# A change to a kernel

A Trainium2 kernel in Tile. Each change is traced through the code before it is run; then its result is given, and at the end why.

## The inputs

From the reference program:

~~~python
D_MODEL = 1024
BATCH = 1
SEQ = 2048
DEPTH = 1
CTX_LEN = 256
GRID_W = 64
ATT_HEADS = 8
ATT_KV_HEADS = 2
ATT_GROUP = ATT_HEADS // ATT_KV_HEADS
ATT_HEAD_DIM = 64
ATT_WIDTH = ATT_HEADS * ATT_HEAD_DIM
ATT_KV_WIDTH = ATT_KV_HEADS * ATT_HEAD_DIM
AXIS_DIM = ATT_HEAD_DIM // 2
ROPE_THETA = 10000.0
Q_BLOCK = 128
HG_HEADS = 4
HG_HEAD_DIM = 128
HG_WIDTH = HG_HEADS * HG_HEAD_DIM
MIX_WIDTH = ATT_WIDTH + HG_WIDTH
CHUNK = 64
D_FF = ((8 * D_MODEL // 3 + 255) // 256) * 256
EPS = 1e-6
IN_SIZES = (ATT_WIDTH, ATT_KV_WIDTH, ATT_KV_WIDTH, HG_WIDTH, HG_WIDTH, HG_WIDTH, HG_WIDTH, HG_WIDTH)
IN_COLS = sum(IN_SIZES)
IN_SPLIT_IDX = tuple(int(v) for v in np.cumsum(IN_SIZES)[:-1])
kernel_name = "hymba_gqa_hgrn2_prefix_dit_block"
_drawn_inputs = setup_inputs
def setup_inputs(seed: int = 0) -> dict:
    key = jax.random.key(seed)
    ks = jax.random.split(key, 17)
    nrm = lambda k, shape, s: jax.random.normal(k, shape, jnp.float32) * s
    return {
        "x": nrm(ks[0], (BATCH, SEQ, D_MODEL), 1.0),
        "c": nrm(ks[1], (BATCH, D_MODEL), 1.0),
        "ctx": nrm(ks[2], (BATCH, CTX_LEN, D_MODEL), 1.0),
        "c_ctx": nrm(ks[3], (D_MODEL,), 1.0),
        "w_mod": nrm(ks[4], (DEPTH, D_MODEL, 6 * D_MODEL), 0.5 * D_MODEL ** -0.5),
        "b_mod": nrm(ks[5], (DEPTH, 6 * D_MODEL), 0.02),
        "g_norm1": 1.0 + nrm(ks[6], (DEPTH, D_MODEL), 0.02),
        "w_in": nrm(ks[7], (DEPTH, D_MODEL, IN_COLS), D_MODEL ** -0.5),
        "g_q": 1.0 + nrm(ks[8], (DEPTH, ATT_HEAD_DIM), 0.02),
        "g_k": 1.0 + nrm(ks[9], (DEPTH, ATT_HEAD_DIM), 0.02),
        "lb_raw": nrm(ks[10], (DEPTH + 1, 2, HG_WIDTH), 0.5),
        "g_hg": 1.0 + nrm(ks[11], (DEPTH, HG_HEAD_DIM), 0.02),
        "w_out": nrm(ks[12], (DEPTH, MIX_WIDTH, D_MODEL), MIX_WIDTH ** -0.5),
        "g_norm2": 1.0 + nrm(ks[13], (DEPTH, D_MODEL), 0.02),
        "w_gu": nrm(ks[14], (DEPTH, D_MODEL, 2 * D_FF), D_MODEL ** -0.5),
        "w_down": nrm(ks[15], (DEPTH, D_FF, D_MODEL), D_FF ** -0.5),
        "g_final": 1.0 + nrm(ks[16], (D_MODEL,), 0.02),
    }
def setup_inputs(seed=0):
    import zlib
    import numpy as np
    out = dict(_drawn_inputs(seed))
    spreads = {}
    factors = {'ctx': 8.0,
     'c_ctx': 7.014,
     'g_norm1': 8.0,
     'g_q': 8.0,
     'g_k': 8.0,
     'lb_raw': 8.0,
     'g_hg': 8.0,
     'g_norm2': 8.0,
     'g_final': 2.861}
    for name, (base, spread) in spreads.items():
        noise = np.random.default_rng([zlib.crc32(name.encode()), seed]).standard_normal(out[name].shape)
        drawn = base * np.exp(spread * noise) if base else spread * noise
        out[name] = __import__('jax').numpy.asarray(drawn.astype(out[name].dtype))
    for name, factor in factors.items():
        out[name] = (out[name] * factor).astype(out[name].dtype)
    return out
~~~

## The kernel

This version passes the check below. Parts that the changes do not touch are left out, as marked.

~~~python
from contextlib import ExitStack
import numpy as np
import concourse.bass as bass
import concourse.tile as tile
from concourse import mybir
from concourse._compat import with_exitstack
F32 = mybir.dt.float32
F32R = mybir.dt.float32r
I32 = mybir.dt.int32
AF = mybir.ActivationFunctionType
ALU = mybir.AluOpType
AX = mybir.AxisListType
P = 128
D = 1024
KT = D // P
T = 2048
NC_TOK = 256
NTOK = T + NC_TOK
DFF = 2816
NFF = DFF // P
# ... lines 21 to 27 left out
SP = 1
# ... lines 29 to 41 left out
LEFT = ("A11", "A12", "A22", "S1", "S2", "S3", "S4")
RIGHT = ("T1", "T2", "T3", "T4")
# ... lines 44 to 53 left out
def block_kernel(ctx: ExitStack, tc: tile.TileContext, a: dict, out: bass.AP, dbg=None):
    nc = tc.nc
    PSUM = bass.MemoryType.PSUM
    f32v = lambda t: t.bitcast(F32)
    def pool(stack, name, bufs=1, space=None, side=None):
        kw = dict(name=name, bufs=bufs, reuse_waits="tile", side=side)
        if space is not None:
            kw["space"] = space
        return stack.enter_context(tc.tile_pool(**kw))
# ... lines 63 to 79 left out
    NHF = NFF // 2
    s_hid = [{n: dram(f"s_hid{j}{n}", [NHF, P, 512]) for n in LEFT} for j in range(2)]
    s_wt = {n: dram(f"s_w{n}", [NHF, P, 512]) for n in RIGHT}
# ... lines 83 to 105 left out
    def columns(sp, ps, name, srcs, dst, tag="rw"):
        n = sum(v.shape[0] for v in srcs)
        rw = sp.tile([P, 512], F32, tag=tag, name=f"rw_{name}", **({"bufs": QE} if tag == "qe" else {}))[:32, :P]
# ... lines 109 to 112 left out
        pt = ps.tile([P, 512], F32, tag="t", name=f"pt_{name}")
        nc.tensor.transpose(pt[:, :n], rw[:n], ident[:n, :n])
        nc.vector.tensor_copy(dst, pt[:, :n])
    with ExitStack() as st:
# ... lines 117 to 126 left out
        columns(sm, ps_t, "b", [a["b_mod"][0, :2 * D].rearrange("(k p) -> k p", p=P)], bcol)
# ... lines 128 to 160 left out
        lr = sm.tile([P, 2, 8], F32, name="lr", bufs=1)
        columns(sm, ps_t, "lb", [a["lb_raw"][l].rearrange("d (h p) -> (d h) p", p=P) for l in range(2)],
                lr.rearrange("p a k -> p (a k)"))
        lm = sm.tile([P, 8], F32, name="lm", bufs=1)
        nc.vector.tensor_tensor(lm, lr[:, 0, :], lr[:, 1, :], op=ALU.max)
        for l in range(2):
            nc.vector.tensor_tensor(lr[:, l, :], lr[:, l, :], lm, op=ALU.subtract)
        nc.scalar.activation(lr, lr, AF.Exp)
        nc.vector.tensor_tensor(lm, lr[:, 0, :], lr[:, 1, :], op=ALU.add)
        nc.vector.reciprocal(lm, lm)
        for l in range(2):
            nc.vector.tensor_tensor(lbc[:, l, :], lr[:, l, :], lm, op=ALU.mult)
    with ExitStack() as st:
        pool(st, "rowpad", side="right").tile([P, 96], F32, name="rowpad")
        wst_p = pool(st, "wst", 1, side="right")
        w_pools = [pool(st, "wA", 1), pool(st, "wB", 1, side="right")]
# ... lines 177 to 183 left out
        xp = ExitStack()
        xpp = pool(xp, "xp", 4, side="right")
        xp2 = pool(xp, "xp2", 1, side="right")
        ps_mm = pool(st, "ps_mm", 4, PSUM)
        nchunk = [0]
        def load_w(pieces):
# ... lines 190 to 193 left out
            for c0, n in pieces:
                nc.sync.dma_start(ws[:, :, o:o + n],
                                  a["w_in"][0, :, c0:c0 + n].rearrange("(k p) c -> p k c", p=P))
# ... lines 197 to 210 left out
        with ExitStack() as p1:
            ps_x = pool(p1, "ps_x", 4, PSUM)
            xh = pool(p1, "xh", 2)
            for gr in list(range(1, NTOK // 256)) + [0]:
                if gr == 0:
                    xp.close()
                    hTc = pool(st, "hTc", side="right")
                    hT[0] = [hTc.tile([P, KT, 256], F32R, name=f"hT{w}0") for w in "hl"]
                    xp2 = pool(p1, "xp3", 2, side="right")
# ... lines 220 to 223 left out
                for j in range(2):
                    xt = (xpp if gr else xp2).tile([P, D], F32, tag="xt", name=f"xt{gr}_{j}")
                    nc.sync.dma_start(xt, src[j * P:(j + 1) * P, :])
                    if gr:
                        jk = xp2.tile([P, D], F32, tag="jk", name=f"jk{gr}_{j}")
# ... lines 229 to 232 left out
                    rs = rstd_from(sm, ss, D, 1, f"x{gr}_{j}")
# ... lines 234 to 240 left out
                for kk in range(KT // 2):
                    pt = ps_x.tile([P, 512], F32, tag="t", name=f"xT{gr}_{kk}")
                    for i in range(2):
                        for j, xt in enumerate(xs):
                            k = 2 * kk + i
                            nc.tensor.transpose(pt[:, i * 256 + j * P:i * 256 + (j + 1) * P],
                                                xt[:, k * P:(k + 1) * P], ident)
                    hh = xh.tile([P, 512], F32, tag="h", name=f"h{gr}_{kk}")
                    for i in range(2):
                        k = 2 * kk + i
                        cs = slice(i * 256, (i + 1) * 256)
                        if kk == 1:
                            nc.scalar.activation(hh[:, cs], pt[:, cs], AF.Identity,
                                                 scale=modc[:, mo, k:k + 1], bias=modc[:, mo + 1, k:k + 1])
                        else:
                            nc.vector.tensor_scalar(hh[:, cs], pt[:, cs], modc[:, mo, k:k + 1],
# ... lines 257 to 262 left out
        evF = pool(st, "evF", 1, side="right")
        qp = pool(st, "qp", 1, side="right")
# ... lines 265 to 291 left out
        def mm_cols(pm, w, b, c0):
            n = sizes[b]
            for k in range(KT):
                for i, (wi, hi) in enumerate(((0, 0), (0, 1), (1, 0))):
                    nc.tensor.matmul(pm[:, :n], w[wi][:, k, c0:c0 + P], hT[b][hi][:, k, :],
                                     start=(k == 0 and i == 0), stop=(k == KT - 1 and i == 2))
        def mm_rows(pm, w, b, j):
            for k in range(KT):
                for i, (wi, hi) in enumerate(((0, 0), (1, 0), (0, 1))):
# ... lines 301 to 313 left out
        def jobs_f(h, w):
            t0 = 0
            for b, n in enumerate(sizes):
# ... lines 317 to 328 left out
        def tiles_of(ctx_too):
            t = 0
            for b, n in enumerate(sizes):
# ... lines 332 to 371 left out
        def qk_side(t, c):
# ... lines 373 to 409 left out
            if isq:
# ... lines 411 to 415 left out
                pt = ps_q.tile([P, 512], F32R, tag="pq", name=f"p{name}")
                for i in range(4):
                    half, pr = i // 2, i % 2
                    o = (1 - half) * n + pr * P
                    nc.tensor.transpose(pt[:, i * P:(i + 1) * P], sk[:, o:o + P], identr)
                nc.scalar.activation(sk, f32v(pt), AF.Copy)
# ... lines 422 to 425 left out
            else:
# ... lines 427 to 432 left out
                pt = ps_q.tile([P, 512], F32R, tag="pq", name=f"p{name}")
                for g in range(2):
                    nc.tensor.transpose(pt[:, g * P:(g + 1) * P], sk[:, g].rearrange("p a d -> p (a d)"),
                                        identr)
                nc.scalar.activation(sf[:, :256], f32v(pt[:, :256]), AF.Copy)
# ... lines 438 to 440 left out
        def first_maxima():
            k0, kq = (w_pools[(len(steps) - 2) % 2].tile([P, KT, 256], F32R, tag=t, name=f"early{t}")
# ... lines 443 to 474 left out
        side = []
# ... lines 476 to 478 left out
        def pump(n):
            if mqueue and next(mqueue[0], 0) == 0:
                mqueue.pop(0)
            since[0] += 1
            if side and len(active) < n and since[0] >= SP:
                active.append(side.pop(0))
                since[0] = 0
            for gen in list(active):
                if next(gen, 0) == 0:
                    active.remove(gen)
        ones_of = lambda c0: [(c0, 256)]
        steps = [None, None,
# ... lines 491 to 493 left out
        steps += [(jobs_f, h, [(C_FF + h * P, P), (C_FB + h * P, P)]) for h in range(NH)]
        steps += [(jobs_i, c, ones_of(C_I + c * 256)) for c in range(2)]
        mods = list(range(8, 24))
        kv, hq = jobs_kv(0, first[0]), jobs_hq(0, first[1])
        for b in range(4):
            for gen, n in ((kv, 4 if b < 3 else 6), (hq, 2)):
                if b == 3 and gen is hq:
                    next(kv, 0)
                    w = load_w(steps[2][2])
                for _ in range(n):
                    next(gen)
        next(hq, 0)
        side += [qk_side(t, None) for t in range(NTOK // P)]
        order = ExitStack()
        order.enter_context(tc.manual_schedule(engines={mybir.EngineType.PE}))
        for i in range(2, len(steps)):
            f, c, _ = steps[i]
            wn = None
            if i in (3, 4):
                side += [qk_side(t + 2, c0) for t in range(NCH) for c0 in (i - 3,)]
# ... lines 514 to 516 left out
            if i == len(steps) - 2:
# ... lines 518 to 522 left out
            if i == len(steps) - 1:
                early = first_maxima()
            for n, _ in enumerate(f(c, w)):
                if i == len(steps) - 1 and n > 2:
                    next(early, 0)
                if n == 1 and i + 1 < len(steps):
                    wn = load_w(steps[i + 1][2])
# ... lines 530 to 534 left out
        while side or active or mqueue:
            pump(PUMP)
        order.close()
    with ExitStack() as st:
        kvp = pool(st, "kvp", 1, side="right")
        qpl = pool(st, "qpl", 1, side="right")
        sm = pool(st, "sma", 3, side="right")
        pp = pool(st, "pp", 6, side="right")
        op = pool(st, "op", 1, side="right")
        ps_st = pool(st, "ps_st", 3, PSUM, side="right")
        ps_av = pool(st, "ps_av", 1, PSUM, side="right")
        hst = ExitStack()
# ... lines 547 to 554 left out
        class Unit:
# ... lines 556 to 562 left out
            def load(self):
                h, u, n = self.h, self.u, self.n
                self.F = up.tile([P, 512, 2], F32, tag="F", name=f"F{h}{u}", bufs=1)
                nc.sync.dma_start(self.F[:, :n, :].rearrange("p t d -> p (t d)"),
                                  s_f[h][:, self.t0 * 2:(self.t0 + n) * 2])
                if u:
                    self.q = up.tile([P, 512], F32, tag="q", name=f"q{h}{u}", bufs=1)
                    nc.sync.dma_start(self.q, s_hq[h][:, (u - 1) * 512:u * 512])
            def prepare(self):
                h, u, n, F = self.h, self.u, self.n, self.F
                M = up.tile([P, 512], F32, tag="M", name=f"M{h}{u}_0", bufs=4)
                C = up.tile([P, 512], F32, tag="C", name=f"C{h}{u}_0", bufs=4)
                pair = "p (j s) -> p j s"
                nc.scalar.activation(M[:, :n].rearrange(pair, s=2), strided(F[:], 0, [[4, n // 2], [3, 2]]),
                                     AF.Identity, scale=-1.0, bias=1.0)
                nc.scalar.activation(C[:, :n].rearrange(pair, s=2), strided(F[:], 1, [[4, n // 2], [1, 2]]),
                                     AF.Identity, scale=-1.0, bias=1.0)
                self.M, self.C, self.T = M, C, F
                if u:
                    self.A = kp.tile([P, 512], F32, tag="A", name=f"A{h}{u}", bufs=6)
                    self.Q = kp.tile([P, 2, 512], F32, tag="Q", name=f"Q{h}{u}", bufs=6)
                    self.kk = up.tile([P, 512], F32, tag="o", name=f"kk{h}{u}", bufs=2)
                    nc.gpsimd.tensor_tensor(self.kk, M, C, op=ALU.add)
                    for d in range(2):
                        getattr(nc, QI).tensor_tensor(self.Q[:, 1 - d, :], self.q, F[:, :, d], op=ALU.mult)
            def diagonal(self):
# ... lines 589 to 592 left out
                nc.scalar.activation(self.A, pa, AF.Copy)
# ... lines 594 to 604 left out
            def level(self, pa=None):
                h, u, n, lv, M, C, Tt = self.h, self.u, self.n, self.lv, self.M, self.C, self.T
                hs = 1 << lv
                nb = n // hs
                if u:
                    nc.vector.copy_predicated(
                        self.A.rearrange("p (c i t) -> p c i t", i=2, t=64),
# ... lines 612 to 614 left out
                C2 = up.tile([P, 512], F32, tag="C", name=f"C{h}{u}_{lv + 1}", bufs=4)
                g4 = nb // 4
                odim = [[4 * hs, g4], [3 * hs, 2], [1, hs]]
                if nb >= 4:
# ... lines 619 to 624 left out
                    nc.scalar.activation(strided(M2[:], hs, cdim), strided(C[:], hs, cdim), AF.Copy)
                    nc.scalar.activation(strided(C2[:], 0, odim), strided(C[:], 0, odim), AF.Copy)
                if u:
                    Q4 = self.Q.rearrange("p d (j s h) -> p d j s h", s=2, h=hs)
                    T3 = Tt[:, :nb, :].rearrange("p (j s) d -> p j s d", s=2)
                    sh = [P, nb // 2, hs]
                    nc.gpsimd.tensor_tensor(Q4[:, 1, :, 1, :], Q4[:, 1, :, 1, :],
                                            T3[:, :, 0, 0][:, :, None].to_broadcast(sh), op=ALU.mult)
                    nc.gpsimd.tensor_tensor(Q4[:, 0, :, 0, :], Q4[:, 0, :, 0, :],
                                            T3[:, :, 1, 1][:, :, None].to_broadcast(sh), op=ALU.mult)
                T2 = up.tile([P, nb // 2, 2], F32, tag=f"T{lv}", name=f"T{h}{u}_{lv}",
                             bufs=8 if lv == 6 else 2)
                nc.vector.tensor_reduce(T2, Tt[:, :nb, :].rearrange("p (j s) d -> p j d s", s=2),
                                        axis=AX.X, op=ALU.mult)
                self.M, self.C, self.T = M2, C2, T2
                self.lv += 1
            def keys(self, d):
                h, u = self.h, self.u
                pk = ps_h.tile([P, 512], F32, tag="h", name=f"pk{h}{u}{d}")
                for c in range(self.nch):
                    src = (self.M, self.C)[(c + d) % 2]
# ... lines 646 to 668 left out
        class Readout:
# ... lines 670 to 686 left out
            def output(self, u):
                h, A, Q = self.h, self.units[u].A, self.units[u].Q
                po = self.po = ps_h.tile([P, 512], F32, tag="h", name=f"po{h}{u}")
                for c in range(3, -1, -1):
                    g = (u - 1) * 4 + c
                    cs = slice(c * P, (c + 1) * P)
                    nc.tensor.matmul(po[:, cs], A[:, cs], self.V[:, g + 2, :], start=True, stop=False)
                    nc.tensor.matmul(po[:, cs], Q[:, 1, cs], self.S[:, g + 2, :], start=False, stop=False)
                    nc.tensor.matmul(po[:, cs], Q[:, 0, cs], self.states.pop(g), start=False, stop=True)
# ... lines 696 to 710 left out
        class Recurrence:
            def __init__(self):
                self.lanes, self.made, self.ctx = {}, {}, {}
                self.V, self.S, self.heads = {}, {}, {}
                self.starts = {1 + 7 * (n // 2) + 3 * (n % 2): n for n in range(4 * NH)}
                self.beside, self.late = iter(()), None
                self.plan = {}
                for n in range(4 * NH):
                    r, h = 8 + 7 * (n // 2) + 3 * (n % 2), n // 4
                    self.at(r, 0, self.close, n, 0)
                    self.at(r, 1, self.close, n, 1)
# ... lines 722 to 728 left out
                    else:
                        self.at(r, 2, self.forward, n)
                        self.at(r, 4, self.readout, h)
                        steps = [(self.chain, 4), (self.output, 4), (self.chain, 3), (self.output, 3),
# ... lines 733 to 735 left out
                        for (f, u), (d, j) in zip(steps, places):
                            self.at(r + d, j, f, h, u)
            def at(self, r, j, f, *args):
                assert (r, j) not in self.plan
                self.plan[r, j] = f, args
# ... lines 741 to 744 left out
            def context(self, h):
                c = self.ctx[h] = Unit(h, 0)
                c.load()
# ... lines 748 to 753 left out
            def close(self, n, d):
                self.made[n].keys(d)
# ... lines 756 to 760 left out
            def forward(self, n):
                self.made[n].forward(self.V[n // 4], self.S[n // 4])
            def readout(self, h):
                self.heads[h] = Readout(h, self.V[h], self.S[h],
                                        {u: self.made[4 * h + u - 1] for u in range(1, 5)}, self.ctx[h])
# ... lines 766 to 771 left out
            def begin(self, r):
                n = self.starts.get(r)
                if n is not None:
                    self.lanes[n % 2] = self.made[n]
# ... lines 776 to 778 left out
                if n is not None:
                    self.made[n] = Unit(n // 4, n % 4 + 1)
                    self.made[n].load()
# ... lines 782 to 784 left out
            def step(self, r, j):
                if self.late is not None and (r, j) in self.plan:
                    self.flush()
                if (r, j) in self.plan:
                    f, args = self.plan.pop((r, j))
                    f(*args)
                if r in self.starts:
                    u = self.made[self.starts[r]]
# ... lines 793 to 816 left out
        class Item:
            def __init__(self, n, qt, g):
                self.n, self.qt, self.g = n, qt, g
                self.nm = f"{qt}_{g}"
                self.pairs, self.sums, self.av = {}, {}, None
            def load(self):
                self.qa = qpl.tile([P, 512], F32R, tag="qa", name=f"qa{self.nm}", bufs=3)
                src = s_q[self.g][self.qt]
                for dup in range(2):
                    nc.sync.dma_start(f32v(self.qa[dup * 64:(dup + 1) * 64, :]),
                                      src[0].rearrange("d h x -> d (h x)"))
# ... lines 828 to 830 left out
            def chunk(self, c):
                if c == 0:
                    self.mn = sm.tile([P, 4, 5], F32, tag="mn", name=f"mn{self.nm}")
                s = ps_mx.tile([P, 512], F32, tag="x", name=f"mx{self.nm}_{c}")
# ... lines 835 to 847 left out
                if c == 17:
                    self.neg = sm.tile([P, 4], F32, tag="neg", name=f"neg{self.nm}")
                    nc.vector.tensor_reduce(self.neg, self.mn, axis=AX.X, op=ALU.min)
            def maxima(self):
                pm = ps_h.tile([P, 512], F32, tag="h", name=f"pn{self.nm}")
                nc.tensor.transpose(pm[:4, :P], self.neg, ident)
                mr = sm.tile([4, P], F32R, tag="mr", name=f"mr{self.nm}", bufs=2)
# ... lines 855 to 857 left out
            def scores(self, k):
                nm = f"{self.nm}_{k}"
                p = k // 2
                if k % 2 == 0:
                    self.pairs[p] = pp.tile([P, 1024], F32, tag="p", name=f"p{self.nm}_{p}")
                s = ps_st.tile([P, 512], F32, tag="s", name=f"s{nm}")
# ... lines 864 to 871 left out
            def add(self, p):
                t = self.sums[p // 3] = op.tile([P, 1024], F32, tag="ps", name=f"ps{self.nm}_{p}")
                nc.gpsimd.tensor_tensor(t, self.pairs[p - 1], self.pairs[p], op=ALU.add)
            def products(self, k0):
                if k0 == 0:
                    self.av = ps_av.tile([P, 512], F32, tag="av", name=f"av{self.nm}")
# ... lines 878 to 885 left out
                for n, t in enumerate((self.sums.pop(b), self.pairs[3 * b + 2])):
# ... lines 887 to 891 left out
            def drain(self):
                self.ot = op.tile([P, 256], F32, tag="ot", name=f"ot{self.nm}")
                nc.scalar.activation(self.ot, self.av[:, :256], AF.Copy)
                self.li = op.tile([P, P], F32, tag="li", name=f"li{self.nm}")
                nc.vector.reciprocal(self.li, self.av[:, 256:384])
            def finish(self, ps, tag):
                pb = ps.tile([P, 512], F32, tag=tag, name=f"pb{self.nm}")
                for e in range(2):
                    nc.tensor.matmul(pb[:, e * P:(e + 1) * P], pick[:, e, :], self.li, start=True, stop=True)
                oo = op.tile([P, 256], F32, tag="oo", name=f"oo{self.nm}")
# ... lines 902 to 924 left out
        chunks, loads = {}, {}
# ... lines 926 to 931 left out
        border = ExitStack()
        border.enter_context(tc.manual_schedule(engines={mybir.EngineType.SP, mybir.EngineType.PE, mybir.EngineType.DVE}))
        items[0].load()
        nc.sync.dma_start(f32v(KS[0]), s_k[0])
        items[1].load()
# ... lines 937 to 943 left out
        for x in range(-6, 0):
            for n, c in chunks.pop(x):
# ... lines 946 to 948 left out
        outputs = {k for k, (f, _) in rec.plan.items() if f == rec.output}
        for x in range(NKT * NIT + 1):
            n, k = divmod(x, NKT)
            item = items[n] if n < NIT else None
            if item is None:
                rec.begin(2 * NIT)
                assert not chunks and not rec.lanes and not rec.plan and rec.late is None
# ... lines 956 to 958 left out
                border.close()
                hst.close()
                p5 = ctx.enter_context(ExitStack())
                ep = pool(p5, "ep", 3)
                wop = pool(p5, "wop")
                wo = [[wop.tile([P, D], F32R, name=f"wo{w}{k}") for w in "hl"] for k in range(KT)]
                gate1 = wop.tile([P, D], F32, name="gate1")
# ... lines 966 to 969 left out
                for k in range(KT):
                    ws = wsp.tile([P, D], F32, tag="ws", name=f"wos{k}")
# ... lines 972 to 975 left out
                nc.sync.dma_start(gate1, rows_bcast(modrow[0, 2 * D:3 * D]))
                mixed = {}
                def mix_token(t):
                    rw = slice(t * P, (t + 1) * P)
                    mx = mp.tile([P, D], F32, tag="mix", name=f"mix{t}")
# ... lines 981 to 987 left out
                    pt = ps_mt.tile([P, 512], F32, tag="t", name=f"mt{t}")
                    for i in range(4):
                        nc.tensor.transpose(pt[:, i * P:(i + 1) * P], mx[:, 512 + i * P:512 + (i + 1) * P], ident)
                    for kk, (src, eng) in enumerate(((mx[:, :512], nc.gpsimd), (pt, nc.vector))):
# ... lines 992 to 1004 left out
            if x == NKT:
                border.close()
                border.enter_context(tc.manual_schedule(engines={mybir.EngineType.PE, mybir.EngineType.DVE}))
            if k == 6 and n + 2 < NIT:
                items[n + 2].load()
# ... lines 1010 to 1014 left out
            for m, c in chunks.pop(x, ()):
# ... lines 1016 to 1020 left out
            made = iter(())
            for hr, j in STEPS.get(k, ()):
# ... lines 1023 to 1028 left out
                if j != 5:
                    next(rec.beside, 0)
                else:
                    made = rec.round()
# ... lines 1033 to 1036 left out
            pending.append(made)
            if k % BATCH == LAGT - 1:
                made = [m for m in pending]
                pending.clear()
                for m in made:
                    next(m, 0)
# ... lines 1043 to 1045 left out
                for m in made:
                    next(m, 0)
    with ExitStack() as st:
        sm = pool(st, "smf", 4, side="right")
        pool(st, "padf", side="right").tile([P, 32], F32, name="padf")
        vA = pool(st, "vA", 8 * KT // 2, side="right")
        tmp = pool(st, "tmp", 10, side="right")
        ps0 = pool(st, "ps0", 4, PSUM, "right")
        t512 = lambda n: tmp.tile([P, 512], F32, tag="x", name=n)
        KH = KT // 2
        raw, V = {}, {}
        serial = [0]
        def slot(pl, dt=F32R):
            serial[0] += 1
            return pl.tile([P, 512], dt, tag="x", name=f"x{serial[0]}")
        def parts(name, src, eng, ph, pl):
            hi, lo = slot(ph), slot(pl)
# ... lines 1063 to 1067 left out
        def project_token(t):
            rw = slice(t * P, (t + 1) * P)
            mh, ml = mixed.pop(t)
            xn = [t512(f"xn{t}{hf}") for hf in range(2)]
            x1 = mp.tile([P, D], F32, tag="x1", name=f"x1_{t}")
# ... lines 1073 to 1076 left out
            for hf in range(2):
                cs = slice(hf * 512, (hf + 1) * 512)
                py = ps_y.tile([P, 512], F32, tag="y", name=f"y{t}_{hf}")
                for k in range(KT):
                    for i, (m, w) in enumerate(((mh, wo[k][0]), (mh, wo[k][1]), (ml, wo[k][0]))):
# ... lines 1082 to 1087 left out
                    mix_token((t + 1) % NCH)
            nc.sync.dma_start(s_x1[rw, :], x1)
            s1 = sm.tile([P, 1], F32, tag="ss", name=f"ss1_{t}")
            nc.vector.tensor_tensor(s1, ss[:, 0:1], ss[:, 1:2], op=ALU.add)
            rs = rstd_from(sm, s1, D, 1, f"x2_{t}")
            for hf in range(2):
                nc.vector.tensor_scalar(xn[hf], x1[:, hf * 512:(hf + 1) * 512], rs, None, op0=ALU.mult)
            return xn
        def normed_block(blk, xns):
            tb = blk % 2
            for k in range(KT):
                pt = ps0.tile([P, 512], F32, tag="b", name=f"nt{blk}_{k}")
                for j in range(4):
                    o = k % 4 * P
                    nc.tensor.transpose(pt[:, j * P:(j + 1) * P], xns[j][k // 4][:, o:o + P], ident)
                r, kr = divmod(k, KT // 2)
                x = slot(vA if blk >= 2 else ep if blk == 0 else vB, F32)
                if blk == 1 and k % 2:
                    nc.scalar.activation(x, pt, AF.Identity, scale=modc[:, 4, k:k + 1], bias=modc[:, 5, k:k + 1])
                else:
                    nc.vector.tensor_scalar(x, pt, modc[:, 4, k:k + 1], modc[:, 5, k:k + 1],
                                            op0=ALU.mult, op1=ALU.add)
                if blk < 2:
                    nc.sync.dma_start(s_h2[blk][:, k, :], x)
                else:
                    raw[r, tb, kr] = x
                if blk == 2:
                    parts(("B11", "B21")[r], x, nc.vector if k % 2 else nc.gpsimd, vA, vA)
                if k % 2:
                    yield
        def early_sums():
            for (r, tb), (r0, tb0), (r1, tb1) in (((0, 0), (0, 1), (0, 0)), ((0, 1), (1, 1), (0, 1))):
                for k in range(KH):
                    nc.vector.tensor_tensor(raw[r, tb, k], raw[r0, tb0, k], raw[r1, tb1, k], op=ALU.subtract)
                yield
        before = iter(())
        early = iter(())
        for blk in (2, 3, 0, 1):
            xns = []
            for j in range(4):
                xns.append(project_token(blk * 4 + j))
                if j < 2:
                    next(before, 0)
                    next(before, 0)
                else:
                    next(early, 0)
            before = normed_block(blk, xns)
            if blk == 3:
                early = early_sums()
        p5.close()
        wraw = pool(st, "wraw", 2, side="right")
        vB = pool(st, "vB", 6 * KH, side="right")
        ps1 = pool(st, "ps1", 4, PSUM, "right")
        bank = lambda n, p: p.tile([P, 512], F32, tag="b", name=n)
        def build(pair):
            def diff(x, y):
                t = t512(f"d{serial[0]}_{len(V)}")
                nc.vector.tensor_tensor(t, x, y, op=ALU.subtract)
                return t
            if pair == 0:
                V.clear()
                for tb in range(2):
                    for k in range(KT):
                        x = raw[k // KH, tb, k % KH] = slot(vA, F32)
                        nc.sync.dma_start(x, s_h2[tb][:, k, :])
                    yield
                for r, n in enumerate(("B11", "B21")):
                    for k in range(KH):
                        parts(n, raw[r, 0, k], nc.vector, vA, vA)
                    yield
                for _ in early_sums():
                    yield
            T1 = [raw.pop((0, 0, k)) for k in range(KH)]
            for t in T1:
                parts("T1", t, nc.gpsimd if pair else nc.vector, vB, vB)
            yield
            T2 = T1
            for k, t in enumerate(T1):
                nc.vector.tensor_tensor(t, raw[1, 1, k], t, op=ALU.subtract)
            for t in T2:
                parts("T2", t, nc.vector, vB, vB)
            yield
            for k in range(KH):
                parts("B22", raw.pop((1, 1, k)), nc.gpsimd if pair else nc.vector, vB, vB)
            yield
            T4 = [diff(raw.pop((1, 0, k)), T2.pop(0)) for k in range(KH)]
            for k in range(KH):
                parts("T3", raw.pop((0, 1, k)), nc.vector, vA, vA)
            yield
# ... lines 1177 to 1193 stand in the diff
                    def parts(n, src, eng):
                        hi, lo = ((wva if n in ("A11", "A12") else wvb).tile([P, H, P], F32R, tag="v", name=f"{n}{x}{nm}")
                                  for x in "hl")
                        nc.scalar.activation(hi, src, AF.Copy)
                        eng.tensor_tensor(lo, src, f32v(hi), op=ALU.subtract)
                        out[n] = hi, lo
                    def total(n, x, y, op):
                        t = wsum.tile([P, H, P], F32, tag="s", name=f"{n}{nm}")
                        nc.gpsimd.tensor_tensor(t, x, y, op=op)
                        return t
                    parts("A11", a11, nc.vector)
                    parts("A12", a12, nc.vector)
                    yield out
                    s1 = total("S1", a21, a22, ALU.add)
                    parts("S1", s1, nc.gpsimd)
                    s2 = total("S2", s1, a11, ALU.subtract)
                    parts("S2", s2, nc.vector)
                    s4 = total("S4", a12, s2, ALU.subtract)
                    parts("S4", s4, nc.vector)
                    s3 = total("S3", a11, a21, ALU.subtract)
                    parts("S3", s3, nc.gpsimd)
                    parts("A22", a22, nc.gpsimd)
                    yield out
                def product(acc, w, x, start, stop):
                    for k in range(KH):
                        for i, (wi, xi) in enumerate(((0, 0), (0, 1), (1, 0))):
                            nc.tensor.matmul(acc, w[wi][:, k, :], x[xi][k],
                                             start=(start and k == 0 and i == 0),
# ... lines 1222 to 1227 stand in the diff
                    product(A, W["A11"], V["B11"], True, False)
                    r0 = t512(f"r0{pair}_{ff}")
                    nc.scalar.activation(r0, A, AF.Copy)
# ... lines 1231 to 1239 stand in the diff
                    nm = f"{pair}_{ff}"
                    ws, W, A, r0 = nxt
# ... lines 1242 to 1253 stand in the diff
                    r4 = t512(f"r4{nm}")
# ... lines 1255 to 1268 stand in the diff
                    if n + 1 < NFF:
# ... lines 1270 to 1275 stand in the diff
                        store("A22", j, r1)
                        (a11, a21), (a12, a22) = h[0], h[1]
                        s3, s2, s4 = (t512(f"s{i}{nm}") for i in "324")
                        nc.gpsimd.tensor_tensor(s3, a11, a21, op=ALU.subtract)
                        store("S3", j, s3)
                        nc.gpsimd.tensor_tensor(a21, a21, a22, op=ALU.add)
                        store("S1", j, a21)
                        nc.gpsimd.tensor_tensor(s2, a21, a11, op=ALU.subtract)
                        store("S2", j, s2)
                        nc.gpsimd.tensor_tensor(s4, a12, s2, op=ALU.subtract)
                        store("S4", j, s4)
                        h = {}
                        next(side, 0)
        quadrant = lambda r, c, j: a["w_down"][0, (r * NHF + j) * P:(r * NHF + j + 1) * P, c * 512:(c + 1) * 512]
        def right_sums():
            for j in range(NHF):
                b = {}
                for r in range(2):
                    for c in range(2):
                        t = b[r, c] = tmp.tile([P, 512], F32, tag="x", name=f"wq{j}{r}{c}")
                        nc.sync.dma_start(t, quadrant(r, c, j))
                nc.vector.tensor_tensor(b[0, 0], b[0, 1], b[0, 0], op=ALU.subtract)
                nc.sync.dma_start(s_wt["T1"][j], b[0, 0])
                nc.vector.tensor_tensor(b[0, 1], b[1, 1], b[0, 1], op=ALU.subtract)
                nc.sync.dma_start(s_wt["T3"][j], b[0, 1])
                nc.vector.tensor_tensor(b[1, 1], b[1, 1], b[0, 0], op=ALU.subtract)
                nc.sync.dma_start(s_wt["T2"][j], b[1, 1])
# ... lines 1303 to 1309 stand in the diff
                dwb = pool(d2, "dwb", 4)
                y1p = pool(d2, "y1p", 4)
# ... lines 1312 to 1336 stand in the diff
                        hi, lo = (slot(vA) if pair == 0 else
                                  (dwa, dwb)[i % 2].tile([P, 512], F32R, tag="p", name=f"{x}{pair}_{i}{f}")
                                  for x in ("dh", "dl"))
                        nc.scalar.activation(hi, src, AF.Copy)
                        nc.vector.tensor_tensor(lo, src, f32v(hi), op=ALU.subtract)
                        ready[i].append((hi, lo))
                ys, sss = {}, {}
                row = lambda tb, t: slice(((pair * 2 + tb) * 4 + t) * P, ((pair * 2 + tb) * 4 + t + 1) * P)
                def rows(tb, t):
                    y = ys[tb, t] = (y0p, y1p)[tb].tile([P, D], F32, tag="y", name=f"y{pair}{tb}{t}")
                    nc.sync.dma_start(y, s_x1[row(tb, t), :])
                def square(tb, cb, t):
                    cs = slice(cb * 512, (cb + 1) * 512)
                    if (tb, t) not in sss:
                        sss[tb, t] = sm.tile([P, 2], F32, tag="ssd", name=f"ssf{pair}{tb}{t}", bufs=8)
                    x = t512(f"sq{pair}{tb}{cb}{t}")
                    nc.scalar.activation(x, ys[tb, t][:, cs], AF.Square, accum_out=sss[tb, t][:, cb:cb + 1])
                def norm(tb, t):
                    s1 = sm.tile([P, 1], F32, tag="ss", name=f"ss1f{pair}{tb}{t}")
                    nc.vector.tensor_tensor(s1, sss[tb, t][:, 0:1], sss[tb, t][:, 1:2], op=ALU.add)
                    return rstd_from(sm, s1, D, 1, f"xf{pair}{tb}{t}")
                def emptied(n, acc, t):
                    tb, cb = plan[n][5]
                    last = n == len(plan) - 1
                    cs = slice(cb * 512, (cb + 1) * 512)
                    y = ys[tb, t]
                    x = t512(f"yg{pair}{n}{t}")
# ... lines 1364 to 1378 left out
                                                       op0=ALU.mult, op1=ALU.mult)
                        nc.scalar.activation(y[:, 512:], y[:, 512:], AF.Copy, scale=rs)
                        nc.sync.dma_start(out[0, row(1, t), :], y)
                def mms(i, t):
                    n, j = steps[i]
                    start, stop = plan[n][3:5]
                    (lh, ll), (rh, rl) = ready[i]
                    for f, (l, r) in enumerate(((lh, rh), (lh, rl), (ll, rh))):
# ... lines 1387 to 1394 stand in the diff
                for i, (n, j) in enumerate(steps):
                    bk, start = plan[n][2:4]
# ... lines 1397 to 1404 stand in the diff
                        rows((i - 2) // 4, (i - 2) % 4)
                    if i == 10:
                        nc.sync.dma_start(gfin, rows_bcast(a["g_final"]))
                    if i < len(steps) - kept:
                        for t in range(4):
                            mms(i, t)
                    if pending:
                        emptied(*pending.pop(0))
                    if j == NHF - 1 and n < len(plan) - 1:
                        pending += [(n, cur[t], t) for t in range(4)]
                    if i >= 4 and i % 6 == 0:
                        next(side, 0)
                for t in range(4):
# ... lines 1418 to 1430 stand in the diff
    col = np.tile(np.arange(64, dtype=np.float32), T // 64)
    ar, ac = row[:, None] * inv, col[:, None] * inv
    ang = np.concatenate([ar, ar, ac, ac], axis=-1).astype(np.float32).astype(np.float64)
    sgn = np.concatenate([-np.ones(16), np.ones(16)] * 2)
    rope = np.stack([np.cos(ang), np.sin(ang) * sgn], axis=1).astype(np.float32)
    i = np.arange(P)
    mask = np.stack(
        [((i[:, None] >> lv) ^ (i[None, :] >> lv)) == 1 for lv in range(7)], axis=1
# ... lines 1439 to 1441 left out
_INS = ["x", "c", "ctx", "c_ctx", "w_mod", "b_mod", "g_norm1", "w_in", "g_q", "g_k", "lb_raw",
        "g_hg", "w_out", "g_norm2", "w_gu", "w_down", "g_final"]
_OUTS = [((1, T, D), "float32")]
def kernel(**inputs):
# ... lines 1446 to 1455 left out
    outs = [nc.dram_tensor(f"out_{i}_dram", s, mybir.dt.from_np(np.dtype(d)), kind="ExternalOutput").ap()
            for i, (s, d) in enumerate(_OUTS)]
# ... lines 1458 to 1461 left out
~~~

## The check

Each version is built for the chip and then run in the instruction-level simulator with its race detector on. The run must end, and the outputs must be finite and agree with the reference within bounds. A version can fail by a data race, a semaphore race, a deadlock, NaN or inf, wrong values, a read of memory that it has not written, or a refusal by the build. The simulator fills memory that was never written with NaN and refuses most reads of bytes that still belong to an earlier tile. Tile gives a tile its slot at its first write; tiles of one tag take their slots in the order in which the code first writes them, while other ready work may be reordered; a deadlock over slots is found when the kernel is built.

## Change 1, to the kernel above

~~~diff
--- before.py
+++ after.py
@@ -1177,17 +1177,29 @@
             for t in T4:
                 parts("T4", t, nc.gpsimd if pair else nc.vector, vA, vA)
             yield
-        def hidden(pair, side, made):
+        order = [j + half * NHF for j in range(NHF) for half in range(2)]
+        fetched = {}
+        def fetch(pair, ff):
+            gu = fetched[pair, ff] = [wraw.tile([P, KT, P], F32, tag=f"w{ab}", name=f"w{pair}_{ff}{ab}")
+                                      for ab in range(2)]
+            for ab, w in enumerate(gu):
+                c0 = ab * DFF + ff * P
+                nc.sync.dma_start(w, a["w_gu"][0, :, c0:c0 + P].rearrange("(k p) c -> p k c", p=P))
+        SPE = mybir.EngineType.SP
+        loads = ExitStack()
+        def fixed_loads(on):
+            if on:
+                loads.enter_context(tc.manual_schedule(engines={SPE}))
+            else:
+                loads.close()
+        def hidden(pair, side, made, tail):
             with ExitStack() as d1:
                 wva = pool(d1, "wva", 8)
                 wsum = pool(d1, "wsum", 4)
                 wvb = pool(d1, "wvb", 12)
                 def weights(ff):
                     nm = f"{pair}_{ff}"
-                    g, u = (wraw.tile([P, KT, P], F32, tag=f"w{ab}", name=f"w{nm}{ab}") for ab in range(2))
-                    for ab, w in enumerate((g, u)):
-                        c0 = ab * DFF + ff * P
-                        nc.sync.dma_start(w, a["w_gu"][0, :, c0:c0 + P].rearrange("(k p) c -> p k c", p=P))
+                    g, u = fetched.pop((pair, ff))
                     H = KT // 2
                     a11, a12, a21, a22 = g[:, :H], g[:, H:], u[:, :H], u[:, H:]
                     out = {}
@@ -1222,6 +1234,8 @@
                                              stop=(stop and k == KH - 1 and i == 2),
                                              skip_group_check=True)
                 def first(ff):
+                    if (pair, ff) not in fetched:
+                        fetch(pair, ff)
                     ws = weights(ff)
                     W = next(ws)
                     A = bank(f"pA{pair}_{ff}", ps0)
@@ -1231,9 +1245,13 @@
                     return ws, W, A, r0
                 def store(n, j, t):
                     nc.sync.dma_start(s_hid[pair][n][j], t)
-                order = [j + half * NHF for j in range(NHF) for half in range(2)]
+                border = ExitStack()
+                if pair:
+                    border.enter_context(tc.manual_schedule(engines={mybir.EngineType.PE}))
                 with tc.high_priority():
                     nxt = first(order[0])
+                    if (pair, order[1]) not in fetched:
+                        fetch(pair, order[1])
                 h = {}
                 for n, ff in enumerate(order):
                     half, j = divmod(ff, NHF)
@@ -1242,12 +1260,16 @@
                     B, C = (bank(f"p{b}{nm}", ps1) for b in "BC")
                     if n:
                         next(ws)
+                    if n == 2 and not pair:
+                        fixed_loads(False)
+                    if n == NFF - 1 and pair:
+                        fixed_loads(True)
+                    if n == NFF - 1:
+                        tail()
                     product(C, W["A12"], V["B21"], True, True)
                     nc.vector.tensor_tensor(r0, C, r0, op=ALU.add)
                     nc.scalar.activation(r0, r0, AF.Silu)
                     if n == 0:
-                        for _ in before:
-                            pass
                         next(ws)
                         next(made, 0)
                     product(B, W["S1"], V["T1"], True, False)
@@ -1255,14 +1277,17 @@
                     nc.scalar.activation(r4, B, AF.Copy)
                     next(made, 0)
                     product(A, W["S2"], V["T2"], False, False)
+                    next(before, 0)
                     r1 = t512(f"r1{nm}")
                     nc.scalar.activation(r1, A, AF.Copy)
                     next(made, 0)
                     product(B, W["S4"], V["B22"], False, True)
+                    next(before, 0)
                     nc.vector.tensor_tensor(r1, B, r1, op=ALU.add)
                     nc.scalar.activation(r1, r1, AF.Silu)
                     next(made, 0)
                     product(A, W["S3"], V["T3"], False, False)
+                    next(before, 0)
                     nc.vector.tensor_tensor(r4, A, r4, op=ALU.add)
                     nc.gpsimd.tensor_tensor(r1, r1, r4, op=ALU.mult)
                     next(made, 0)
@@ -1270,6 +1295,10 @@
                         nxt = first(order[n + 1])
                     product(A, W["A22"], V["T4"], False, True)
                     nc.vector.tensor_tensor(r0, A, r0, op=ALU.mult)
+                    if n == 0:
+                        for _ in before:
+                            pass
+                        border.close()
                     h[half] = r0, r1
                     store(("A11", "A12")[half], j, r0)
                     if half:
@@ -1303,7 +1332,23 @@
                 nc.vector.tensor_tensor(b[1, 0], b[1, 0], b[1, 1], op=ALU.subtract)
                 nc.sync.dma_start(s_wt["T4"][j], b[1, 0])
                 yield
-        def down(pair, side):
+        AHEAD = 4
+        direct = {"B11": (0, 0), "B21": (1, 0), "B22": (1, 1)}
+        plan = [("A11", "B11", "A", True, False, (0, 0)), ("S1", "T1", "B", True, False, (1, 1)),
+                ("S2", "T2", "A", False, False, (0, 1)), ("S4", "B22", "B", False, True, (0, 1)),
+                ("S3", "T3", "A", False, False, (1, 1)), ("A12", "B21", "C", True, True, (0, 0)),
+                ("A22", "T4", "A", False, True, (1, 0))]
+        steps = [(n, j) for n in range(len(plan)) for j in range(NHF)]
+        raws = {}
+        def load(pair, i):
+            if i >= len(steps):
+                return
+            n, j = steps[i]
+            ln, rn = plan[n][:2]
+            t = raws[pair, i] = wraw.tile([P, D], F32, tag=f"w{i % 2}", name=f"lr{pair}_{i}")
+            nc.sync.dma_start(t[:, :512], s_hid[pair][ln][j])
+            nc.sync.dma_start(t[:, 512:], quadrant(*direct[rn], j) if rn in direct else s_wt[rn][j])
+        def down(pair, side, tail):
             with ExitStack() as d2:
                 y0p = pool(d2, "y0p", 4)
                 dwa = pool(d2, "dwa", 4)
@@ -1312,25 +1357,11 @@
                 rowp = pool(d2, "rowp")
                 gate2 = rowp.tile([P, D], F32, name=f"gate2{pair}")
                 gfin = rowp.tile([P, D], F32, name=f"gfin{pair}")
-                direct = {"B11": (0, 0), "B21": (1, 0), "B22": (1, 1)}
-                plan = [("A11", "B11", "A", True, False, (0, 0)), ("S1", "T1", "B", True, False, (1, 1)),
-                        ("S2", "T2", "A", False, False, (0, 1)), ("S4", "B22", "B", False, True, (0, 1)),
-                        ("S3", "T3", "A", False, False, (1, 1)), ("A12", "B21", "C", True, True, (0, 0)),
-                        ("A22", "T4", "A", False, True, (1, 0))]
-                steps = [(n, j) for n in range(len(plan)) for j in range(NHF)]
-                raws, ready = {}, {}
-                def load(i):
-                    if i >= len(steps):
-                        return
-                    n, j = steps[i]
-                    ln, rn = plan[n][:2]
-                    t = raws[i] = wraw.tile([P, D], F32, tag=f"w{i % 2}", name=f"lr{pair}_{i}")
-                    nc.sync.dma_start(t[:, :512], s_hid[pair][ln][j])
-                    nc.sync.dma_start(t[:, 512:], quadrant(*direct[rn], j) if rn in direct else s_wt[rn][j])
+                ready = {}
                 def exact(i):
                     if i >= len(steps):
                         return
-                    t = raws.pop(i)
+                    t = raws.pop((pair, i))
                     ready[i] = []
                     for f in range(2):
                         src = t[:, f * 512:(f + 1) * 512]
@@ -1387,8 +1418,9 @@
                         nc.tensor.matmul(cur[t], l[:, t * P:(t + 1) * P], r, start=(start and j == 0 and f == 0),
                                          stop=(stop and j == NHF - 1 and f == 2), skip_group_check=True)
                 with tc.high_priority():
-                    for i in range(3):
-                        load(i)
+                    for i in range(AHEAD):
+                        if (pair, i) not in raws:
+                            load(pair, i)
                     exact(0)
                 banks, pending = {}, []
                 kept = 2 if pair else 4
@@ -1397,8 +1429,14 @@
                     if j == 0 and start:
                         banks[bk] = [bank(f"pd{pair}{bk}{t}", ps0 if bk == "A" else ps1) for t in range(4)]
                     cur = banks[bk]
-                    load(i + 3)
                     exact(i + 1)
+                    load(pair, i + AHEAD)
+                    if i == 12 and pair:
+                        fixed_loads(False)
+                    if i == len(steps) - 6 and pair:
+                        fixed_loads(True)
+                    if i == len(steps) - kept:
+                        tail()
                     if i == 0:
                         nc.sync.dma_start(gate2, rows_bcast(modrow[0, 5 * D:6 * D]))
                     if 2 <= i < 10:
@@ -1418,13 +1456,19 @@
                     for i in range(len(steps) - kept, len(steps)):
                         mms(i, t)
                     emptied(len(plan) - 1, cur[t], t)
-        hidden(1, right_sums(), build(1))
+        def loads_down(pair):
+            for i in range(AHEAD):
+                load(pair, i)
+        def loads_hidden():
+            for ff in order[:2]:
+                fetch(0, ff)
+        hidden(1, right_sums(), build(1), lambda: loads_down(1))
         todo = build(0)
-        down(1, todo)
+        down(1, todo, loads_hidden)
         for _ in todo:
             pass
-        hidden(0, iter(()), iter(()))
-        down(0, iter(()))
+        hidden(0, iter(()), iter(()), lambda: None)
+        down(0, iter(()), lambda: None)
 def _constants():
     inv = np.float32(10000.0) ** (-np.arange(0, 32, 2, dtype=np.float32) / np.float32(32))
     row = np.repeat(np.arange(T // 64, dtype=np.float32), 64)
~~~

### Trace

1. The diff, hunk by hunk.
 - `fetched`, `fetch` and `fixed_loads` are new; `order` moves out of `hidden`. `fetch` writes wraw tags `w0`/`w1` (2 slots each); `fixed_loads` holds SP in program order.
 - `weights` pops `fetched` in place of loading; `first` fetches when nothing is there.
 - `hidden` gets `tail`, a PE `manual_schedule` for pair 1 until the end of n = 0, and an early fetch of `order[1]`.
 - At n = 0 the drain `for _ in before` leaves its place ahead of `next(ws)`/`next(made, 0)`. It becomes three single `next(before, 0)` calls after the S2, S4 and S3 products, plus a drain after A22. This touches pools vB, ps0 and DRAM `s_h2[1]`.
 - `plan`, `steps`, `raws` and `load` move out of `down`; `AHEAD` is 4; `exact(i + 1)` now precedes `load(pair, i + AHEAD)`.
 - `down` gets `tail`; the calls at the end pass `loads_down(1)` and `loads_hidden`.

2. wraw in `hidden`. Each ff takes one slot of `w0` and one of `w1`. For pair 1, ff `order[0]` and `order[1]` fill both. At n = 1, `if n: next(ws)` emits the last reads of `order[1]`, and `first(order[2])` then fetches into the slot of `order[0]`, whose reads ended at n = 0's `next(ws)`. At n = 20, `order[21]` takes the slot of `order[19]`. Every earlier owner is fully read in code order, so this closes.

3. Tail of hidden(1), n = 21. `next(ws)` stands before `tail()`, so both tiles of `order[21]` have had all their reads emitted when loads 0..3 take `w0, w1, w0, w1`. Each load writes 512 + 512 columns of a [P, 1024] tile, the same size as [P, 8, 128]. Are the DRAM bytes there? Loads 0..3 read `s_hid[1]["A11"][0..3]`, stored at n = 0, 2, 4, 6 by `store(("A11", "A12")[half], j, r0)`, and w_down directly through `direct["B11"]`. The writes come earlier in the code, on tensors Tile tracks. Closed.

4. `down` with AHEAD = 4. Loads 0..3 fill four slots. At i = 0, `exact(0)` and `exact(1)` precede `load(pair, 4)`, which takes the slot of load 0. A middle trip, i = 40, has `exact(41)` and then load 44 into the slot of load 40. There are 7 × 11 = 77 steps; at i = 75 (kept = 2), `exact(76)` reads the last raw and `loads_hidden` then fetches two ff into emptied slots. Closed.

5. `fixed_loads`. It is on at n = 21 of hidden(1), off at i = 12 of down(1), on at i = 71, off at n = 2 of hidden(0). The calls balance, and an ExitStack may be entered again after `close()`. In code order no load waits on a later release, by steps 2 to 4.

6. The moved drain. `before` is `normed_block(1, xns)`, freshly made in the last trip of `for blk in (2, 3, 0, 1)`, and nothing of it has run. For blk 1 each k does `pt = ps0.tile(... tag="b")`, four transposes, and `x = slot(vA if blk >= 2 else ep if blk == 0 else vB, F32)`. A copy from pt into x follows, then a DMA to `s_h2[1]`; it yields after each odd k. So the x tiles need vB slots, eight in all.

7. Who else holds vB? It is `pool(st, "vB", 6 * KH, side="right")`: 24 slots, and `slot` gives every tile the tag `"x"`. `build(1)` puts T1, T2 and B22 there: `parts("T1", t, ..., vB, vB)` takes hi and lo for 4 values of k, so 8 slots, and T2 and B22 take 8 each. That is 24 of 24. Are these short-lived? `product(B, W["S1"], V["T1"], ...)`, `product(A, W["S2"], V["T2"], ...)` and `product(B, W["S4"], V["B22"], ...)` run in all 22 trips. The slots are therefore not released before n = 21. Previously the drain put all eight x tiles ahead of T1, so their DMAs could release them first.

8. The new sequence by hand, hidden(1), n = 0, counting vB.
 - `next(made, 0)`: T1, 8 held.
 - `next(made, 0)` after S1: T2, 16 held.
 - `next(before, 0)` after S2: x for k = 0, 1, 18 in use; the two are freed by their DMAs.
 - `next(made, 0)`: B22, 8 tiles, in the six free slots plus the two freed. Now 24 are held by T1, T2 and B22.
 - `next(before, 0)` after S4: x for k = 2, 3. No slot is free.
 The first write of x at k = 2 must wait for a release that comes only after a product of n = 21.

9. Can the kernel get to n = 21 with x unwritten? The pt of k = 2 stays held in ps0, since only the blocked copy reads it; k = 3 likewise. ps0 has 4 slots, and tag `"b"` is first written in code order: pA of `order[0]`, pt 0, pt 1 (released), pt 2, pt 3, then pt 4 and pt 5 from `next(before, 0)` after S3. Held are pA, pt 2, pt 3 and pt 4, and pt 5 finds none. pA is released only after the A22 product and its read into r0, which stand later.

10. Could PE go past pt 5 to finish A22? For pair 1, `border.enter_context(tc.manual_schedule(engines={mybir.EngineType.PE}))` keeps PE in code order until `border.close()` at the end of n = 0, so the transposes into pt 5 stand before A22. Even with PE free the cycle stays: the drain emits pt 6 and pt 7 too, while pt 2 and onward keep their banks until vB frees. pA of later trips follows them in tag order, and without those the n = 21 products never run. Reordering other ready work does not help, since tiles of one tag are first written in code order.

11. Could a left-out line release T1 early? Lines 1063 to 1067 are the rest of `parts`; whatever they do, the printed products read T1, T2 and B22 at every n. The vB size is printed and the diff does not change it.

12. Weighing. The wraw prefetch and the SP order close. The moved `before` drain needs x slots of vB after T1, T2 and B22 have filled all 24, and those are freed only by work behind the blocked transposes. The cycle holds on every schedule, and Tile's slot allocation finds it at build time. The forecast is a deadlock.

Verdict before the run: it deadlocks (chance of passing: 4 in 100).

### Result

The version deadlocked.

~~~text
DeadlockException: Deadlock detected!
Tile x67_21704 (needed by I-21705, InstTensorScalarPtr from kernel.py::1108) is waiting for a slot of tag 'x' of pool 'vB' (bufs=24); all of that tag's slots are held by x41_21591, x42_21592, x43_21595, x44_21596, x45_21599, x46_21600, x47_21603, x48_21604, x49_21625, x50_21626, x51_21629, x52_21630, x53_21633, x54_21634, x55_21637, x56_21638, x59_21671, x60_21672, x61_21675, x62_21676, x63_21679, x64_21680, x65_21683, x66_21684.
Tile w1_21_22252 (needed by I-22254, InstDMACopy from kernel.py::1187) is waiting for a slot of tag 'w1' of pool 'wraw' (bufs=2); all of that tag's slots are held by w1_11_21942, w1_121_22111.
Tile nt1_5_21761 (needed by I-21762, InstMatmult from kernel.py::1102) is waiting for a slot of tag 'b' of pool 'ps0' (bufs=4); all of that tag's slots are held by nt1_2_21699, nt1_3_21707, nt1_4_21753, pA1_0_21528.
Tile pC1_12_22152 (needed by I-22181, InstMatmult from kernel.py::1232) is waiting for a slot of tag 'b' of pool 'ps1' (bufs=4); all of that tag's slots are held by pB1_11_21841, pB1_1_22010, pC1_11_21842, pC1_1_22011.
Tile w1_130_22420 (needed by I-22422, InstDMACopy from kernel.py::1187) is waiting for a slot of tag 'w0' of pool 'wraw' (bufs=2); all of that tag's slots are held by w1_120_22110, w1_20_22251.
Tile A11h1_2_22255 (needed by I-22257, InstActivation from kernel.py::1209) is waiting for a slot of tag 'v' of pool 'wva' (bufs=8); all of that tag's slots are held by A11h1_11_21787, A11h1_12_22114, A11h1_1_21945, A11l1_11_21788, A11l1_12_22115, A11l1_1_21946, A12h1_12_22118, A12l1_12_22119.
Tile S4h1_1_22026 (needed by I-22028, InstActivation from kernel.py::1209) is waiting for a slot of tag 'v' of pool 'wvb' (bufs=12); all of that tag's slots are held by A22h1_0_21587, A22h1_11_21867, A22l1_0_21588, A22l1_11_21868, S2h1_11_21851, S2h1_1_22020, S2l1_11_21852, S2l1_1_22021, S3h1_11_21863, S3l1_11_21864, S4h1_11_21857, S4l1_11_21858.
[cut]
~~~

## Trying a fix

Step 8 found this: x67 is x at k = 2, and the 24 holders are T1 (x41 to x48), T2 (x49 to x56) and B22 (x59 to x66). Step 9 names the ps0 holders. The repair tried here emits all x tiles before B22, still between products.

~~~diff
--- before.py
+++ after.py
@@ -1271,22 +1271,23 @@
                     nc.scalar.activation(r0, r0, AF.Silu)
                     if n == 0:
+                        next(before, 0)
                         next(ws)
                         next(made, 0)
                     product(B, W["S1"], V["T1"], True, False)
+                    next(before, 0)
                     r4 = t512(f"r4{nm}")
                     nc.scalar.activation(r4, B, AF.Copy)
                     next(made, 0)
                     product(A, W["S2"], V["T2"], False, False)
-                    next(before, 0)
+                    for _ in before:
+                        pass
                     r1 = t512(f"r1{nm}")
                     nc.scalar.activation(r1, A, AF.Copy)
                     next(made, 0)
                     product(B, W["S4"], V["B22"], False, True)
-                    next(before, 0)
                     nc.vector.tensor_tensor(r1, B, r1, op=ALU.add)
                     nc.scalar.activation(r1, r1, AF.Silu)
                     next(made, 0)
                     product(A, W["S3"], V["T3"], False, False)
-                    next(before, 0)
                     nc.vector.tensor_tensor(r4, A, r4, op=ALU.add)
                     nc.gpsimd.tensor_tensor(r1, r1, r4, op=ALU.mult)
@@ -1297,6 +1298,4 @@
                     nc.vector.tensor_tensor(r0, A, r0, op=ALU.mult)
                     if n == 0:
-                        for _ in before:
-                            pass
                         border.close()
                     h[half] = r0, r1
~~~

T1, T2 and the eight x tiles make 24 slots of vB, so none waits; B22 then takes the slots that the DMAs to s_h2[1] release. All transposes now precede r1, so the eight xn tiles no longer crowd the ten slots of tmp. No space is added. What remains is a fault in the fixed SP or PE order that the first deadlock hid; the printed order shows none, so a pass is likely. Chance of passing: 83 in 100.

The patched version passed the check.

The run confirms that the patched version builds and passes; it was not run on a chip. It tests the hunks only together. The patch cures the fault: all eight x tiles ask for `vB` before B22 does. It gives up the pieces after S4, S3 and A22, and the drain after S2 emits the last four transposed blocks together. Giving x slots outside `vB` would be another place to mend, if space allows.

## Why change 1 failed

The deciding rules come from the check's statement: a tile gets its slot at its first write, and tiles of one tag are first written in code order. A release that lies behind the blocked write cannot help it. Before the change, `for _ in before` stood ahead of `next(made, 0)`, so all eight x tiles took slots of `vB` before T1 and could leave through their DMAs.

On a chip. The build stops while the instructions are being ordered, so no program exists and nothing reaches a chip.

The trace in hindsight. The forecast of a deadlock was right, and by the true cause. Steps 7 and 8 decided it, and step 9 foresaw the holders in ps0.

Step 10 has one false clause: after naming pt 6 and pt 7 it says "pA of later trips follows them in tag order". The pA of the next trip is written by `nxt = first(order[n + 1])`, which stands before A22 and the drain, so it comes between pt 5 and pt 6. Its aside about PE left free was not run; the cycle does not need it.

Step 11 met left-out lines of `parts`. The holder list settles that those tiles stay held.

The patched version bears the cause out: it leaves the size of `vB` as it was and still holds PE to code order through n = 0, moves the x tiles and their transposes ahead of B22, and passes.

To carry over. When a generator's steps are moved among other allocations, count the shared tag's slots in the new order, and check that no release that a waiting tile needs depends on work that can come only after that tile's first write, be it through data, through the order in which a tag's tiles are first written, or on an engine held to code order.
